# A change to a kernel

A Trainium2 kernel in raw Bass. Each change is traced through the code before it is run; then its result is given, and at the end why.

## The inputs

From the reference program:

~~~python
D_MODEL = 2048
BATCH = 1
SEQ = 256
DEPTH = 1
D_CONV = D_MODEL // 2
CONV_WIDTH = 3
N_HEADS = 16
N_KV_HEADS = 4
HEAD_DIM = 64
D_ATTN = N_HEADS * HEAD_DIM
D_KV = N_KV_HEADS * HEAD_DIM
WINDOW = 128
BLOCK = 128
ROPE_THETA = 10000.0
N_BRANCH = 2
D_FF = 5632
EPS = 1e-6
SPLIT_SIZES = (D_CONV, D_CONV, D_CONV, D_ATTN, D_KV, D_KV, D_MODEL, D_MODEL)
SPLIT_POINTS = tuple(int(p) for p in np.cumsum(SPLIT_SIZES)[:-1])
D_IN_PROJ = int(sum(SPLIT_SIZES))
D_MIX = D_MODEL
CONV_CH = D_MIX // 2
N_Q_HEADS = (D_MIX - CONV_CH) // HEAD_DIM
N_KV_HEADS_2 = 2
GQA_GROUP = N_Q_HEADS // N_KV_HEADS_2
ATTN_CH = N_Q_HEADS * HEAD_DIM
KV_CH = N_KV_HEADS_2 * HEAD_DIM
IN_COLS = 2 * CONV_CH + ATTN_CH + 2 * KV_CH
CONV_K = 31
ROT_DIM = HEAD_DIM // 4
ROPE_THETA_2 = 500000.0
N_KEYS = 128
N_EXPERTS = N_KEYS * N_KEYS
PEER_HEADS = 8
PEER_KEY_DIM = 256
PEER_HALF = PEER_KEY_DIM // 2
PEER_TOPK = 16
PEER_CHUNK = 128
_drawn_inputs = setup_inputs
def setup_inputs(seed=0):
    out = dict(first_inputs(seed))
    for name, value in second_inputs(seed + 1).items():
        if name != "x":
            out[name + "_2"] = value
    return out
def setup_inputs(seed=0):
    import zlib
    import numpy as np
    out = dict(_drawn_inputs(seed))
    spreads = {}
    factors = {'b_gate': 4.656,
     'sink_logits': 8.0,
     'norm1_g_2': 2.89,
     'conv_ln_g_2': 13.504,
     'conv_ln_b_2': 13.058,
     'q_norm_g_2': 7.602,
     'k_norm_g_2': 8.0,
     'attn_sinks_2': 164.902,
     'conv_dw_b_2': 6.001,
     'norm2_g_2': 5.788}
    for name, (base, spread) in spreads.items():
        noise = np.random.default_rng([zlib.crc32(name.encode()), seed]).standard_normal(out[name].shape)
        drawn = base * np.exp(spread * noise) if base else spread * noise
        out[name] = __import__('jax').numpy.asarray(drawn.astype(out[name].dtype))
    for name, factor in factors.items():
        out[name] = (out[name] * factor).astype(out[name].dtype)
    return out
~~~

## The kernel

This version passes the check below. Parts that the changes do not touch are left out, as marked.

~~~python
from contextlib import ExitStack
import numpy as np
import concourse.bass as bass
from concourse import mybir
F32 = mybir.dt.float32
F32R = mybir.dt.float32r
BF16 = mybir.dt.bfloat16
I32 = mybir.dt.int32
U32 = mybir.dt.uint32
ALU = mybir.AluOpType
ACT = mybir.ActivationFunctionType
AX = mybir.AxisListType
D = 2048
S = 256
# ... lines 15 to 18 left out
CONSTS = {}
PARAMS = {}
def _columns(table, sizes):
    at = 0
    for name, n in sizes:
# ... lines 24 to 40 stand in the diff
    put("mask1", np.where(np.abs(k - q) <= 128, 0.0, -1e30))
    put("mask2", np.where((k <= q) & (q - k < 128), 0.0, -1e30))
    inv = np.float32(10000.0) ** (-np.arange(32, dtype=np.float32) / np.float32(32))
    ang = (q.astype(np.float32) * inv[None, None, :]).astype(np.float32)
    put("cos", np.concatenate([np.cos(ang), np.cos(ang)], -1))
    put("sin", np.concatenate([-np.sin(ang), np.sin(ang)], -1))
    invf = np.float32(500000.0) ** (-np.arange(0, 16, 2, dtype=np.float32) / np.float32(16))
    put("invf", np.tile(invf, (128, 1)))
    put("iota", np.tile(np.arange(128), (128, 1)))
    return c
def transforms():
    n = 288
    def wave(f, s):
        ang = 2.0 * np.pi * ((np.asarray(f)[:, None] * np.asarray(s)[None, :]) % n) / n
        return np.cos(ang), -np.sin(ang)
    low, high, last = np.arange(128), np.arange(128, 144), np.arange(144, 145)
    def forward(s):
        (lr, li), (hr, hi), (er, _) = wave(low, s), wave(high, s), wave(last, s)
# ... lines 59 to 64 left out
    for t in range(2):
        lr, li, one, other, _, _ = forward(128 * t + np.arange(128))
        part("in")[:, 322 * t:322 * t + 322] = np.concatenate([lr, li, one, other]).T
    lr, li, _, _, same, cross = forward(30 - np.arange(31))
    part("weights")[0:31] = np.concatenate([lr, li, same, cross]).T
    lr, li, one, _, _, _ = forward(np.arange(256))
# ... lines 71 to 73 left out
    back[66, 2] = 1.0
    return d.astype(np.float32)
class Plan:
# ... lines 77 to 86 stand in the diff
    "res1": (0, 2, 2), "ffn_sum": (0, 1, 6), "ffn_spread": (1, 3, 0),
    "f": (0, 1, 2), "taps1": (0, 2, 4), "silu": (0, 1, 0), "glu": (0, 1, 2), "glu_half": (0, 1, 2),
    "d": (0, 0, 2), "dl": (0, 4, 4), "gains": (0, 0, 1), "rot": (0, 0, 3), "rot_sin": (0, 2, 2),
# ... lines 90 to 102 left out
PE_, ACT_, DVE_ = range(3)
TAKEN = {
    "q": ((DVE_, 7),), "kv": ((DVE_, 8), (ACT_, 2)), "ct": ((DVE_, 1),), "pr": ((DVE_, 1),), "cb": ((DVE_, 1),),
    "ga": ((DVE_, 2),), "ya": ((DVE_, 2),), "gt": ((DVE_, 2),), "yb": ((DVE_, 2),), "res1": ((DVE_, 2),),
    "f": ((DVE_, 1),), "d": ((DVE_, 2),), "dl": ((DVE_, 2),), "h2": ((DVE_, 2),), "q2": ((DVE_, 2),),
    "o2": ((DVE_, 2),), "o2_last": ((DVE_, 2),), "wq": ((ACT_, 2),), "wq_both": ((DVE_, 1),), "us": ((DVE_, 1),), "x": ((DVE_, 1),),
    "y": ((DVE_, 2),),
}
THIRDS = (range(0, 4), range(4, 8), range(8, 11))
def third_of(q):
    return next(n for n, th in enumerate(THIRDS) if q in th)
def plan():
    p = Plan()
    p.steps, p.units, p.unit_of = [], [], []
    p.pair, p.last, p.first, p.before, p.prior, p.previous = {}, {}, {}, {}, {}, {}
    p.bank, p.freed = {}, {}
    def emit(*step):
        p.steps.append(step)
# ... lines 121 to 160 left out
    def prepare(n):
        while divided[0] <= min(n, len(p.units) - 1):
            i = divided[0]
            divided[0] += 1
            land(i + NRAW - 1)
            emit("divide", i)
    background, beside, evacuations = [], [], []
# ... lines 168 to 183 left out
        for _ in range(n):
# ... lines 185 to 206 left out
    def product(step_, n, halfway=None):
# ... lines 208 to 214 left out
        both = step_[0] in ("f", "x", "us", "wq_both", "ct", "pr", "cb")
        for u in range(n):
# ... lines 217 to 220 left out
            prepare(len(p.unit_of) + look[0])
            emit("mm", len(p.unit_of))
            p.unit_of.append((step_, u, u == 0, u == n - 1))
# ... lines 224 to 229 left out
    turn = [0]
    holder = [None] * 4
    held = set()
    def spare(step_, r, *by):
        while turn[0] % 4 in held:
            turn[0] += 1
        i = turn[0] % 4
        turn[0] += 1
        p.bank[step_, r], p.freed[step_, r] = i, holder[i] or ()
        holder[i] = tuple((eng, of, k) for eng, of, k in by)
        return i
    def spare_two(step_, *by):
        turn[0] += turn[0] % 2
# ... lines 243 to 248 stand in the diff
        if s == 2:
            yield
        me = ("turn", s, g)
# ... lines 252 to 259 stand in the diff
            for g in range(2):
                me = ("att_q", n, t, g)
                spare(me, 0, (ACT_, me, 1))
                emit(*me)
                yield
            me = ("att_k", n, t)
            spare(me, 0, (DVE_, me, 1))
            emit(*me)
            yield
# ... lines 269 to 275 stand in the diff
            spare(me, 0, (DVE_, me, 1))
            if seen[qt] == 2:
                spare(me, 1, (ACT_, me, 1))
            emit(*me)
        def values(qt, half):
            me = ("att_value", n, qt, half)
            spare(me, 0, (DVE_, me, 1))
# ... lines 283 to 287 left out
        for qt in range(2):
            emit("att_sink", n, qt)
            yield
            emit("att_exp", n, qt, 0)
            yield
            emit("att_exp", n, qt, 1)
# ... lines 294 to 296 left out
            for g in range(4):
                if g < 2:
                    emit("att_exp", n, qt, g + 2)
# ... lines 300 to 313 left out
    def keep_busy(r):
        spare(("busy", r), 0, (PE_, ("busy", r), 1))
        emit("busy", r)
# ... lines 317 to 327 left out
    emit("ident")
# ... lines 329 to 332 left out
    emit("load", 2)
    land(4)
    emit("load", 3)
# ... lines 336 to 350 stand in the diff
        emit("q", g)
    product(("kv",), 8)
    emit("kv")
    background.append(attention(1, (2, 2)))
# ... lines 355 to 360 left out
    emit("gain", 0)
# ... lines 362 to 369 left out
    def mixed(js):
        for j in js:
            me = ("mix", j)
            for t in range(2):
                spare(me, t, (DVE_, me, t + 1))
# ... lines 375 to 524 left out
        me = ("n2_turn", q)
# ... lines 526 to 532 left out
    for _ in turned_scaled(0):
# ... lines 534 to 550 left out
        me = ("keys", g)
# ... lines 552 to 564 left out
        background.extend(choose(t, g) for t in range(2))
# ... lines 566 to 596 left out
        me = ("tables",)
# ... lines 598 to 682 left out
class Waits:
    def __init__(self, e):
        self.e, self.passed = e, {}
    def wait_ge(self, sem, value):
        if self.passed.get(id(sem), 0) < value:
            self.passed[id(sem)] = value
            self.e.wait_ge(sem, value)
# ... lines 690 to 692 left out
def _program(nc, a, out, ctx):
    PLAN = plan()
    UNIT, GROUP_OF, LAST, FIRST = PLAN.units, PLAN.unit_of, PLAN.last, PLAN.first
    def sem(name):
        return ctx.enter_context(nc.semaphore(name))
# ... lines 698 to 706 left out
    CONST = at("CONST", [128, N_CONST])
# ... lines 708 to 713 left out
    RES = at("RES", [128, 2, D])
    UN = at("UN", [128, 2, D])
    gb_at = base[0]
    GB = at("GB", [128, D])
# ... lines 718 to 720 left out
    XX = at("XX", [128, 16, 2, S], F32R)
    XH, XL = XX[:, :, 0, :], XX[:, :, 1, :]
# ... lines 723 to 777 left out
    PS = ctx.enter_context(nc.psum_tensor("PS", [128, 4096], F32))
    def bank(i):
        return PS[:, 512 * i:512 * i + 512]
    def const(name):
        o, n = CONSTS[name]
        return CONST[:, o:o + n]
    def par(name, i, n=1):
        o, _ = PARAMS[name]
        return PAR[:, o + i:o + i + n]
    ident = const("ident")
# ... lines 788 to 812 left out
    ATT = {
        1: (q_tok, k_tok, V1, QT, KT, RES[:].rearrange("p t (h k) -> p (t h) k", k=256),
            UN[:].rearrange("p t (h k) -> p t h k", k=128), const("mask1"), SINK[:, 0, :], 0, 4, (2, 2)),
        2: (Z2[:, :, 0:1024], KD2, V2, QT, KT2, UN[:].rearrange("p t (h k) -> p (t h) k", k=256), PT2,
            const("mask2"), SINK[:, 1, :], 8, 2, (1, 2)),
    }
    STATS = [[SM[:, o + 16 * j:o + 16 * j + 16] for j in range(5)] for o in (32, 112)]
# ... lines 820 to 838 left out
    def spare(step, r=0):
        return bank(4 + PLAN.bank[step, r])
    def dft(name):
        o, n = DFT[name]
        return DF[:, o:o + n]
# ... lines 844 to 850 stand in the diff
    l_aside = {(c, j): sem(f"l_aside{c}_{j}") for c in (3, 4) for j in range(4)}
    l_back = [sem(f"l_back{j}") for j in range(4)]
    l_pass = [sem(f"l_pass{i}") for i in range(2)]
    l_gates = sem("l_gates")
    l_x, l_ident, l_const, l_par, l_small, l_gb, l_gb1, l_bi, l_gb2, l_keys, l_out = [sem("l_" + n) for n in (
        "x", "ident", "const", "par", "small", "gb", "gb1", "bi", "gb2", "keys", "out")]
    def count(engine, step, k=None):
        return PLAN.start[step][engine] + (COUNTS[step[0]][engine] if k is None else k)
    def P(*step, k=None):
        return count(PE_, step, k)
    def A(*step, k=None):
        return count(ACT_, step, k)
    def V(*step, k=None):
        return count(DVE_, step, k)
    def until_free(step, r=0):
        return [((s_pe, s_act, s_dve)[eng], count(eng, of, k)) for eng, of, k in PLAN.freed[step, r]]
# ... lines 867 to 869 left out
    def multiplied(step, u=None):
# ... lines 871 to 876 left out
    s_half = {step: sem("s_half_" + step[0]) for step in HALVES}
    block = ctx.enter_context(nc.Block())
    @block.sync
    def sync(e):
        w = Waits(e)
# ... lines 882 to 891 stand in the diff
                name, g, u, n = UNIT[j]
                if j >= NRAW:
                    w.wait_ge(s_lo, j - NRAW + 1)
                e.dma_start(RAW[:, j % NRAW, 0:n], a[name][g, u]).then_inc(l_raw[j % NRAW], 16)
            elif kind == "gain" and k[0] == 0:
                w.wait_ge(s_dve, V("cb", 1, 1))
                e.dma_start(GB[:], a["norms"][1].partition_broadcast(128)).then_inc(l_gb, 16)
            elif kind == "again":
                w.wait_ge(s_pe, P("att_turn", 1, 1, 3))
                e.dma_start(RES[:], xin).then_inc(l_x, 16)
            elif kind == "gain" and k[0] == 1:
                w.wait_ge(s_dve, V("turn_mul", 1, 3))
                e.dma_start(GB[:], a["norms"][2].partition_broadcast(128)).then_inc(l_gb, 16)
            elif kind == "gain":
                w.wait_ge(s_dve, V("mix", 3))
                e.dma_start(GB1[:], a["norms"][3].partition_broadcast(128)).then_inc(l_gb1, 16)
# ... lines 908 to 928 left out
            elif kind == "store":
                c = slice(512 * k[0], 512 * k[0] + 512)
                for t in range(2):
                    w.wait_ge(s_dve, V("y", 7, k[0], k=t + 1))
                    e.dma_start(out[128 * t:128 * t + 128, c], RES[:, t, c]).then_inc(l_out, 16)
        w.wait_ge(l_out, 128)
    @block.gpsimd
    def gpsimd(e):
        w = Waits(e)
        for step in PLAN.steps:
            kind, *k = step
# ... lines 940 to 946 stand in the diff
                e.dma_start(QKG[:, 0, :], a["qkg"][0].partition_broadcast(128)).then_inc(l_small, 16)
                e.dma_start(QKG[:, 1, :], a["qkg"][1].partition_broadcast(128)).then_inc(l_small, 16)
                e.dma_start(POSI[:], a["pos"]).then_inc(l_small, 16)
            elif kind == "gate_row":
# ... lines 951 to 955 left out
                e.dma_start(BG[j % 2][:], a["b_gate"][512 * j:512 * j + 512].partition_broadcast(128)).then_inc(
                    l_row[j % 2], 16)
            elif kind == "bias":
                w.wait_ge(s_mm, multiplied(LAST_DOWN))
                e.dma_start(BI, a["b_qkv_2"].partition_broadcast(128)).then_inc(l_bi, 16)
# ... lines 961 to 964 left out
            elif kind == "row2":
# ... lines 966 to 968 left out
                e.dma_start(BR, a["b_conv_2"][512 * n:512 * n + 512].partition_broadcast(128)).then_inc(l_row2, 16)
# ... lines 970 to 972 left out
            elif kind == "keys_in":
                w.wait_ge(s_pe, P("ln_turn", 1))
                e.dma_start(GB[:], a["norms"][4].partition_broadcast(128)).then_inc(l_gb2, 16)
# ... lines 976 to 978 left out
    def tensor(e):
        w = Waits(e)
# ... lines 981 to 987 stand in the diff
                w.wait_ge(s_dve, V("att_value", 1, 1, 1))
            elif kind == "res1":
                w.wait_ge(s_dve, V("mix", j))
            elif kind == "f":
                w.wait_ge(s_dve, V("turn", 1, j))
# ... lines 993 to 995 left out
            elif kind in ("h2", "q2"):
                w.wait_ge(s_dve, V("turn", 2, j))
# ... lines 998 to 1064 left out
        for step in PLAN.steps:
# ... lines 1066 to 1068 left out
            elif kind == "busy":
                w.wait_ge(l_ident, 16)
                for s, n in until_free(step):
                    w.wait_ge(s, n)
                for _ in range(12):
                    m = e.matmul(spare(step)[:, 0:128], ident, ident, start=True, stop=True, skip_group_check=True)
                m.then_inc(s_pe, 1)
            elif kind in ("turn", "n2_turn"):
                q = k[-1]
                for t in range(2):
                    w.wait_ge(s_dve, V(*(("turn_mul", *k) if kind == "turn" else ("n2_mul", q)), k=t + 1))
                    for s, n in until_free(step, t):
                        w.wait_ge(s, n)
                    for j in range(4):
# ... lines 1083 to 1088 stand in the diff
                for t in range(2):
                    for s, n in until_free(step, t):
                        w.wait_ge(s, n)
                    for i in range(4):
                        c = 128 * (4 * j + i)
                        m = e.transpose(spare(step, t)[:, 128 * i:128 * i + 128], GAT[:, t, c:c + 128], ident)
                    m.then_inc(s_pe, 1)
            elif kind in ("first_spread", "ffn_spread"):
                w.wait_ge(s_act, A(kind, k=2))
                for s, n in until_free(step):
                    w.wait_ge(s, n)
                for t in range(2):
                    m = e.matmul(spare(step)[:, 128 * t:128 * t + 128], const("mean"), RD[:, t, :], start=True,
                                 stop=True, skip_group_check=True)
                m.then_inc(s_pe, 1)
            elif kind in ("att_q", "att_k"):
                q_in, k_in, nkv = ATT[k[0]][0], ATT[k[0]][1], ATT[k[0]][10]
                w.wait_ge(s_dve, V("kv") if k[0] == 1 else V("hn6", 1))
                for s, n in until_free(step):
                    w.wait_ge(s, n)
                b = spare(step)
                if kind == "att_q":
                    for j in range(4):
                        c = 128 * (4 * k[2] + j)
                        m = e.transpose(b[:, 128 * j:128 * j + 128], q_in[:, k[1], c:c + 128], ident)
# ... lines 1114 to 1117 left out
            elif kind == "att_score":
                a_, qt, g = k
                _, _, _, qc, kc, _, _, _, _, _, nkv, seen = ATT[a_]
                n_k = 128 * seen[qt]
                w.wait_ge(s_act, A("att_q", a_, 1, 1))
                w.wait_ge(s_dve, V("att_k", a_, 1))
# ... lines 1124 to 1133 left out
            elif kind in ("att_turn", "att_turn_one"):
                a_, qt, g = k
                sc, seen = ATT[a_][5], ATT[a_][11]
# ... lines 1137 to 1144 left out
            elif kind == "att_value":
                a_, qt, half = k
                _, _, v_tok, _, _, _, pt, _, _, _, nkv, seen = ATT[a_]
                per = 8 // nkv
                w.wait_ge(s_act, A("kv") if a_ == 1 else A("hn0", 1))
                turned = "att_turn" if seen[qt] == 2 else "att_turn_one"
                w.wait_ge(s_dve, V(turned, a_, qt, 2 * half + 1))
                if seen[qt] == 2:
                    w.wait_ge(s_act, A(turned, a_, qt, 2 * half + 1))
# ... lines 1154 to 1267 left out
    def scalar(e):
        w = Waits(e)
        def copy(dst, src, scale=None):
            return e.activation(dst, src, ACT.Copy) if scale is None else e.activation(dst, src, ACT.Copy, scale=scale)
        for step in PLAN.steps:
            kind, *k = step
            if kind == "divide":
# ... lines 1275 to 1279 left out
                copy(HI[:, i % NHI, 0:n], RAW[:, i % NRAW, 0:n]).then_inc(s_hi, 1)
# ... lines 1281 to 1285 left out
            elif kind in ("turn", "n2_turn"):
                q = k[-1]
                if kind == "n2_turn":
                    w.wait_ge(s_mm, multiplied(("h2", 3)))
                elif k[0]:
                    w.wait_ge(s_mm, multiplied(("gt", 3) if k[0] == 1 else ("f", 10, 1, 1)))
# ... lines 1292 to 1297 stand in the diff
                w.wait_ge(l_xq[g], 16)
                for t in range(2):
                    e.activation(junk0[:, t, c], RES[:, t, c], ACT.Square, accum_out=SSQ[:, t, g:g + 1]).then_inc(s_act, 1)
# ... lines 1301 to 1309 left out
            elif kind in ("first_spread", "ffn_spread"):
                if kind == "first_spread":
                    w.wait_ge(l_const, 16)
# ... lines 1313 to 1315 left out
                for t in range(2):
                    copy(RD[:, t, :], ident, y1[:, t:t + 1]).then_inc(s_act, 1)
                w.wait_ge(s_pe, P(kind))
                copy(RS[:], spare(step)[:, 0:S], 1024.0).then_inc(s_act, 1)
            elif kind == "kv":
                w.wait_ge(s_dve, V("first_sum"))
                for t in range(2):
                    w.wait_ge(s_mm, multiplied(step))
                    w.wait_ge(s_dve, V("kv", k=3 + 5 * t))
                    copy(V1[:, t, :], banks(step)[t][:, 256:512], SM[:, 12 + t:13 + t]).then_inc(s_act, 1)
            elif kind == "att_q":
                a_, t, g = k
                w.wait_ge(s_pe, P(*step))
                copy(ATT[a_][3][:, 4 * g:4 * g + 4, 128 * t:128 * t + 128], four(spare(step)), 0.125).then_inc(s_act, 1)
# ... lines 1330 to 1333 left out
            elif kind == "att_exp":
                a_, qt, g = k
                sc, n = ATT[a_][5], 128 * ATT[a_][11][qt]
                _, ng, _, rsum, _ = STATS[qt]
                w.wait_ge(s_dve, V("att_sink", a_, qt, k=2))
# ... lines 1339 to 1341 left out
            elif kind == "att_div":
                a_, qt, g = k
                sc, n = ATT[a_][5], 128 * ATT[a_][11][qt]
                rd = STATS[qt][4]
                w.wait_ge(s_dve, V("att_exp", a_, qt, g))
                for h in range(4 * g, 4 * g + 4):
                    copy(sc[:, h, 0:n], sc[:, h, 0:n], rd[:, h:h + 1]).then_inc(s_act, 1)
            elif kind == "att_turn":
# ... lines 1350 to 1352 left out
                w.wait_ge(s_dve, V("att_k", a_, 1))
                w.wait_ge(s_pe, P(*step, k=2))
                copy(ATT[a_][6][:, 1, 4 * g:4 * g + 4, :], four(spare(step, 1))).then_inc(s_act, 1)
# ... lines 1356 to 1363 left out
            elif kind == "cw":
# ... lines 1365 to 1367 left out
                for c in range(4):
                    copy(CT[:, c, :], PR[:, c, :], par("cw1", 3 * (4 * half + c) + 1)).then_inc(s_act, 1)
            elif kind in ("ct", "pr", "cb"):
# ... lines 1371 to 1374 left out
                copy(BF[:], halves(step)[:, :, 1, :]).then_inc(s_act, 1)
                if kind == "cb":
# ... lines 1377 to 1379 left out
                    copy(FH[:, n:n + 2, :], CT[:, 2 * i:2 * i + 2, :]).then_inc(s_act, 1)
# ... lines 1381 to 1386 left out
            elif kind == "mix":
# ... lines 1388 to 1390 left out
                for t in range(2):
                    w.wait_ge(s_pe, P(*step, k=t + 1))
                    copy(FH[:, n:n + 4, 128 * t:128 * t + 128], four(spare(step, t))).then_inc(s_act, 1)
# ... lines 1394 to 1402 left out
            elif kind in ("f", "x", "us", "wq_both"):
# ... lines 1404 to 1413 left out
                copy(BF[:] if kind == "f" else BP[:], halves(step)[:, :, 1, :]).then_inc(s_act, 1)
# ... lines 1415 to 1427 left out
            elif kind == "glu":
# ... lines 1429 to 1431 left out
                copy(blocks(FH, q - THIRDS[n][0]), GV[q % 2][:]).then_inc(s_act, 1)
            elif kind == "glu_half":
# ... lines 1434 to 1436 left out
                copy(blocks(FH, q - THIRDS[2][0])[:, 2 * b:2 * b + 2], GV[q % 2][:, 2 * b:2 * b + 2]).then_inc(s_act, 1)
            elif kind == "dl":
                g = k[1]
                c = slice(512 * g, 512 * g + 512)
                for t in range(2):
# ... lines 1442 to 1444 left out
                    e.activation(JUNK[:, t, :], RES[:, t, c], ACT.Square, accum_out=SSQ[:, t, g:g + 1]).then_inc(s_act, 1)
# ... lines 1446 to 1519 left out
            elif kind == "keys":
                g, = k
                w.wait_ge(s_dve, V("att_value", 2, 1, 1))
                for t in range(2):
                    w.wait_ge(s_pe, P("keys", g, k=t + 1))
                    copy(SUB[:, t, 4 * g:4 * g + 4, :], four(spare(step, t))).then_inc(s_act, 1)
# ... lines 1526 to 1530 left out
            elif kind == "gates_out":
# ... lines 1532 to 1536 left out
                for i in range(2):
                    copy(GM[i][:, :, 8 * blk:8 * blk + 8], src[:, 16 * i:16 * i + 16]).then_inc(s_act, 1)
                if blk >= 2:
                    w.wait_ge(l_pass[blk % 2], 16 * (blk // 2))
                copy(PASS[:, blk % 2].rearrange("p i (k s) -> p (i k) s", s=8), src[:, 32:64]).then_inc(s_act, 1)
# ... lines 1542 to 1546 left out
            elif kind == "first_mul":
# ... lines 1548 to 1550 left out
                copy(blocks(GM[0], j), blocks(UF, j)).then_inc(s_act, 1)
            elif kind == "second_mul":
                j, = k
                w.wait_ge(s_dve, V("second_mul", j, k=1))
                copy(blocks(FH, j), HB[:]).then_inc(s_act, 1)
            elif kind == "split_up":
# ... lines 1557 to 1559 left out
                copy(blocks(FH, j), blocks(GM[2] if c == 0 else GM[0], j)).then_inc(s_act, 1)
            elif kind == "split_aside":
# ... lines 1562 to 1564 left out
                copy(blocks(FH, j), HB[:]).then_inc(s_act, 1)
# ... lines 1566 to 1571 left out
            elif kind == "weigh":
# ... lines 1573 to 1575 left out
                copy(blocks(FH, j), HB[:]).then_inc(s_act, 1)
    @block.vector
    def vector(e):
# ... lines 1579 to 1581 left out
        def rstd(step, n, ss, inv_n, v, y):
            e.tensor_scalar(v, ss, inv_n, EPS, ALU.mult, ALU.add).then_inc(s_dve, 1)
# ... lines 1584 to 1590 left out
            e.scalar_tensor_tensor(out=y, in0=ss, scalar=1.5, in1=y, op0=ALU.add, op1=ALU.mult).then_inc(s_dve, 1)
        def rope(step, n, dst, src, t, nh, before):
# ... lines 1593 to 1603 left out
            e.tensor_tensor(dst, dst, z, ALU.add).then_inc(s_dve, 1)
        def taps(step, n, dst, src, name, c):
            e.scalar_tensor_tensor(out=dst[:, 1:S], in0=src[:, 0:S - 1], scalar=par(name, 3 * c), in1=dst[:, 1:S],
                                   op0=ALU.mult, op1=ALU.add).then_inc(s_dve, 1)
            w.wait_ge(s_dve, V(*step, k=n + 1))
            e.scalar_tensor_tensor(out=dst[:, 0:S - 1], in0=src[:, 1:S], scalar=par(name, 3 * c + 2),
                                   in1=dst[:, 0:S - 1], op0=ALU.mult, op1=ALU.add).then_inc(s_dve, 1)
# ... lines 1611 to 1614 left out
        NEG = -3.0e38
        def best(step, n, v, idx, s):
# ... lines 1617 to 1620 left out
            e.match_replace(s, v[:, 0:8], s, NEG).then_inc(s_dve, 1)
# ... lines 1622 to 1632 left out
        def candidates(step, n, h):
            sh = [128, 16, 16]
            e.tensor_tensor(CAND[:, h], v16[:, 32 * h:32 * h + 16].unsqueeze(2).to_broadcast(sh),
                            v16[:, 32 * h + 16:32 * h + 32].unsqueeze(1).to_broadcast(sh), ALU.add).then_inc(s_dve, 1)
# ... lines 1637 to 1639 left out
        def pick(step, n, t, g, side, op, bits):
# ... lines 1641 to 1646 left out
            e.tensor_tensor(CANE[:], first16.unsqueeze(1).to_broadcast([128, 16, 16, 2]),
                            which.rearrange("p (q j) -> p q j", j=2).unsqueeze(2).to_broadcast([128, 16, 16, 2]),
                            ALU.is_equal).then_inc(s_dve, 1)
            w.wait_ge(s_dve, V(*step, k=n + 3))
            for h in range(2):
                e.tensor_tensor(c5[:, h], c5[:, h], f5[:, h, side].unsqueeze(1).to_broadcast([128, 8, 16, 2]),
                                ALU.mult).then_inc(s_dve, 1)
            w.wait_ge(s_dve, V(*step, k=n + 5))
            e.tensor_reduce(half.rearrange("p (q j) -> p q j", j=2), CANE[:].rearrange("p q m j -> p q j m"), AX.X,
                            ALU.add).then_inc(s_dve, 1)
# ... lines 1657 to 1664 left out
        for step in PLAN.steps:
# ... lines 1666 to 1671 left out
            elif kind == "one":
                e.memset(SM[:, 24:25], 1.0).then_inc(s_dve, 1)
            elif kind == "turn_mul":
# ... lines 1675 to 1684 stand in the diff
                else:
                    w.wait_ge(s_act, A("dl", 2, g))
                    w.wait_ge(s_dve, V("gains"))
                    w.wait_ge(s_dve, V("dl", 2, g))
                for t in range(2):
                    e.tensor_tensor(UN[:, t, c], RES[:, t, c], gb[:, c], ALU.mult).then_inc(s_dve, 1)
            elif kind in ("turn", "n2_turn"):
                q = k[-1]
                for t in range(2):
# ... lines 1694 to 1699 stand in the diff
                w.wait_ge(s_dve, V(kind, k=1))
                rstd(step, 1, ss1, 1.0 / D, v1, y1)
            elif kind == "first_cos":
                w.wait_ge(l_const, 16)
                w.wait_ge(s_dve, V("first_sum"))
                for i, name in enumerate(("cos", "sin")):
                    raw = const(name).rearrange("p (t c) -> p t c", t=2)
                    for t in range(2):
                        e.tensor_scalar(CSY[:, i, t, :], raw[:, t, :], y1[:, t:t + 1], None,
                                        ALU.mult).then_inc(s_dve, 1)
            elif kind == "first_spread":
                w.wait_ge(s_act, A("first_spread"))
# ... lines 1712 to 1718 stand in the diff
                    rope(step, 4 * t, q_tok[:, t, 512 * g:512 * g + 512].rearrange("p (h d) -> p h d", d=64),
                         banks(step)[t].rearrange("p (h d) -> p h d", d=64), t, 8,
                         V("q", g, k=4) if t else V("q", 0) if g else 0)
# ... lines 1722 to 1729 left out
            elif kind == "att_k":
                a_, t = k
                nkv = ATT[a_][10]
                w.wait_ge(s_pe, P(*step))
                e.tensor_copy(ATT[a_][4][:, 0:nkv, 128 * t:128 * t + 128],
                              spare(step)[:, 0:128 * nkv].rearrange("p (k s) -> p k s", k=nkv)).then_inc(s_dve, 1)
# ... lines 1736 to 1742 stand in the diff
                    w.wait_ge(s_pe, P(turned, a_, 0, g))
                elif a_ == 1:
# ... lines 1745 to 1756 stand in the diff
                sink = ATT[a_][8]
                w.wait_ge(l_small, 80)
                w.wait_ge(s_dve, V("att_score", a_, qt, 3))
                e.tensor_tensor(mx, mx, sink, ALU.max).then_inc(s_dve, 1)
                w.wait_ge(s_dve, V(*step, k=1))
                e.tensor_scalar(ng, mx, -1.0, None, ALU.mult).then_inc(s_dve, 1)
                e.tensor_tensor(es, sink, mx, ALU.subtract).then_inc(s_dve, 1)
            elif kind == "att_exp":
                a_, qt, g = k
                _, _, es, rsum, rd = STATS[qt]
                c = slice(4 * g, 4 * g + 4)
                w.wait_ge(s_act, A("att_sink", a_, qt))
                w.wait_ge(s_act, A(*step))
                e.tensor_tensor(rd[:, c], rsum[:, c], es[:, c], ALU.add).then_inc(s_dve, 1)
# ... lines 1771 to 1784 left out
            elif kind in ("ct", "pr", "cb"):
# ... lines 1786 to 1788 left out
                e.tensor_tensor(BF[:], halves(step)[:, :, 0, :], BF[:], ALU.add).then_inc(s_dve, 1)
                if kind == "ct":
# ... lines 1791 to 1796 left out
                    e.tensor_tensor(CT[:, c, :], BF[:], RR[:].unsqueeze(1).to_broadcast([128, 2, S]), ALU.mult).then_inc(s_dve, 1)
# ... lines 1798 to 1808 left out
            elif kind == "cw":
# ... lines 1810 to 1814 left out
                e.tensor_tensor(CT, CT, RS[:].unsqueeze(1).to_broadcast([128, 4, S]), ALU.mult).then_inc(s_dve, 1)
            elif kind in ("ga", "gt"):
# ... lines 1817 to 1821 left out
                for t in range(2):
                    e.scalar_tensor_tensor(out=dst[:, t, :], in0=banks(step)[t], scalar=y1[:, t:t + 1], in1=BG[j % 2][:],
                                           op0=ALU.mult, op1=ALU.add).then_inc(s_dve, 1)
# ... lines 1825 to 1831 left out
            elif kind == "yb":
# ... lines 1833 to 1841 left out
                e.tensor_tensor(d, d, GT[:], ALU.add).then_inc(s_dve, 1)
# ... lines 1843 to 1849 left out
            elif kind in ("res1", "d", "dl", "o2", "o2_last", "y"):
# ... lines 1851 to 1856 left out
                for t in range(2):
# ... lines 1858 to 1861 left out
                    e.tensor_tensor(RES[:, t, c], banks(step)[t], RES[:, t, c], ALU.add).then_inc(s_dve, 1)
                if kind == "dl":
                    w.wait_ge(l_gb, 32)
                    w.wait_ge(s_pe, P("turn", 1, 3))
                    w.wait_ge(s_dve, V("dl", 2, g, k=2))
                    for t in range(2):
                        e.tensor_tensor(UN[:, t, c], RES[:, t, c], GB[:, c], ALU.mult).then_inc(s_dve, 1)
            elif kind == "f":
# ... lines 1870 to 1872 left out
                e.tensor_tensor(z, halves(step)[:, :, 0, :], BF[:], ALU.add).then_inc(s_dve, 1)
                w.wait_ge(s_act, A("ffn_spread"))
                w.wait_ge(s_dve, V(*step, k=1))
                e.tensor_tensor(z, z, RS[:].unsqueeze(1).to_broadcast([128, 2, S]), ALU.mult).then_inc(s_dve, 1)
            elif kind == "x":
                c, j, _ = k
                w.wait_ge(s_act, A(*step))
                w.wait_ge(s_dve, V("weigh", c, j - 1) if j else V("weigh", c - 1, 3) if c > 5 else V("split_aside", 4, 3))
                e.tensor_tensor(HB[:, 2 * k[2]:2 * k[2] + 2, :], halves(step)[:, :, 0, :], BP[:],
                                ALU.add).then_inc(s_dve, 1)
            elif kind == "wq_both":
# ... lines 1884 to 1887 left out
                e.tensor_tensor(QH[g % 2][:, 2 * i:2 * i + 2, :], halves(step)[:, :, 0, :], BP[:], ALU.add).then_inc(s_dve, 1)
            elif kind == "us":
# ... lines 1890 to 1895 left out
                e.tensor_tensor(UPS[c][:, 4 * j + 2 * i:4 * j + 2 * i + 2, :], halves(step)[:, :, 0, :],
                                BP[:], ALU.add).then_inc(s_dve, 1)
# ... lines 1898 to 2055 left out
            elif kind == "ln_mean":
                w.wait_ge(s_act, A("conv_out", 3))
                e.tensor_reduce(lmu, LSUM, AX.X, ALU.add).then_inc(s_dve, 1)
# ... lines 2059 to 2071 left out
            elif kind == "n2_mul":
                w.wait_ge(l_gb2, 16)
                w.wait_ge(s_dve, V("n2_sum"))
                for t in range(2):
                    scaled(UN, y1, GB, k[0], t).then_inc(s_dve, 1)
# ... lines 2077 to 2080 left out
            elif kind == "cand0":
                t, g = k
                w.wait_ge(s_dve, V("best", t, g, 3))
                e.tensor_copy(twice, i16.unsqueeze(2).to_broadcast([128, 64, 2])).then_inc(s_dve, 1)
                e.tensor_copy(first16, const("iota")[:, 0:16].unsqueeze(2).to_broadcast([128, 16, 2])).then_inc(s_dve, 1)
# ... lines 2086 to 2088 left out
            elif kind == "pick0":
# ... lines 2090 to 2093 left out
                e.tensor_tensor(dd, v2, v2[:, :, 0:1].to_broadcast([128, 2, 16]), ALU.subtract).then_inc(s_dve, 1)
# ... lines 2095 to 2098 left out
            elif kind == "gate":
# ... lines 2100 to 2102 left out
                e.tensor_reduce(sm, dd, AX.X, ALU.add).then_inc(s_dve, 1)
# ... lines 2104 to 2106 left out
                e.tensor_tensor(dd, dd, sm.unsqueeze(2).to_broadcast([128, 2, 16]), ALU.mult).then_inc(s_dve, 1)
            elif kind == "tables":
                w.wait_ge(s_pe, P("tables"))
                e.tensor_copy(KEYS2[:], const("iota").unsqueeze(2).to_broadcast([128, 128, 2])).then_inc(s_dve, 1)
                for t in range(2):
# ... lines 2112 to 2118 left out
                    e.tensor_tensor(r1, pairs_of(b[:, 0:128]), tg[0], ALU.subtract).then_inc(s_dve, 1)
# ... lines 2120 to 2122 left out
                    e.tensor_tensor(r2, r1, tg[1], ALU.subtract).then_inc(s_dve, 1)
                    w.wait_ge(s_dve, V("tables", k=n + 5))
                    e.tensor_copy(tg[2], r2).then_inc(s_dve, 1)
            elif kind == "onehot":
# ... lines 2127 to 2135 left out
                e.tensor_tensor(OH2[:, i], KEYS2[:].unsqueeze(1).to_broadcast([128, 4, 128, 2]),
                                second.to_broadcast([128, 4, 128, 2]), ALU.is_equal).then_inc(s_dve, 1)
                e.tensor_tensor(eq[:, i], KEYS2[:, 32 * r:32 * r + keys, :].unsqueeze(1).to_broadcast([128, 4, keys, 2]),
                                first.to_broadcast([128, 4, keys, 2]), ALU.is_equal).then_inc(s_dve, 1)
                w.wait_ge(s_dve, V("onehot", r, blk, k=2))
                e.tensor_tensor(goh[:, i], eq[:, i].unsqueeze(2).to_broadcast([128, 4, 3, keys, 2]),
                                TG[:, qs].unsqueeze(3).to_broadcast([128, 4, 3, keys, 2]), ALU.mult).then_inc(s_dve, 1)
            elif kind == "gates_side":
# ... lines 2144 to 2148 left out
                for i in range(2):
                    e.tensor_reduce(GM[PLACE[2 * r + i]][:, :, 8 * blk:8 * blk + 8], src[:, 16 * i:16 * i + 16], AX.X,
                                    ALU.add).then_inc(s_dve, 1)
# ... lines 2152 to 2203 left out
def _columns_of(v):
    v = v.reshape(v.shape[:-1] + (v.shape[-1] // 128, 128))
    return np.moveaxis(np.moveaxis(v, -1, 0), -1, 1).reshape(128, -1)
def kernel(**inputs):
    import concourse.bacc as _bacc
    from concourse.bass_utils import run_bass_kernel_spmd as _run
    g = {k: np.asarray(v) for k, v in inputs.items()}
# ... lines 2211 to 2217 stand in the diff
        "dft": transforms(),
        "conv_w": g["conv_dw_w_2"],
        "conv_b": g["conv_dw_b_2"].reshape(1, 1024),
        "b_conv_2": g["b_in_2"][:2048].reshape(2, 4, 256).transpose(1, 0, 2).reshape(-1),
        "norms": np.stack([g["norm_mix_g"][0], g["norm_ffn_g"][0], g["norm_final_g"], g["norm1_g_2"],
# ... lines 2223 to 2257 left out
~~~

## The check

Each version is built for the chip and then run in the instruction-level simulator with its race detector on. The run must end, and the outputs must be finite and agree with the reference within bounds. A version can fail by a data race, a semaphore race, a deadlock, NaN or inf, wrong values, a read of memory that it has not written, or a refusal by the build. The simulator fills memory that was never written with NaN and refuses most reads of bytes that still belong to an earlier tile. The race detector takes semaphore waits and drains, with what follows from them, as order. Queue order serves between TensorE's matmuls and transposes, except in the row-tile case below; on another engine it does not order a compute instruction's write after an earlier compute instruction's read, whatever the distance. It also counts as data races, when nothing orders them, two engines on one PSUM bank and 32-partition quadrant, reads included; two matmuls from different row tiles of one tiling mode into one bank and quadrant; and two Pool instructions in which different Q7 cores both read or both write the same 16 partitions, the cores being counted from each operand's start partition. A wait on an engine's compute instruction covers its earlier compute instructions. Most reads of SBUF or PSUM bytes last written under another tensor's name are refused, padding included.

## Change 1, to the kernel above

~~~diff
--- before.py
+++ after.py
@@ -24,17 +24,18 @@
         table[name] = (at, n)
         at += n
     return at
-N_CONST = _columns(CONSTS, [("ident", 128), ("mean", 128), ("mask1", 512), ("mask2", 512), ("cos", 128),
+N_CONST = _columns(CONSTS, [("ident", 128), ("gain", 16), ("mean", 128), ("mask1", 512), ("mask2", 512), ("cos", 128),
                             ("sin", 128), ("invf", 8), ("iota", 128)])
 N_PARAM = _columns(PARAMS, [("cw1", 24), ("fw", 264), ("fb", 88), ("lng", 8), ("lnb", 8)])
 DFT = {}
 N_DFT = _columns(DFT, [("in", 644), ("weights", 322), ("out", 768)])
-def constants():
+def constants(gain):
     c = np.zeros((128, N_CONST), np.float32)
     def put(name, a):
         at, n = CONSTS[name]
         c[:, at:at + n] = np.asarray(a, np.float32).reshape(128, n)
     put("ident", np.eye(128))
+    put("gain", _columns_of(gain))
     put("mean", np.full((128, 128), 1.0 / 1024))
     q = np.arange(256).reshape(2, 128).T[:, :, None]
     k = np.arange(256)[None, None, :]
@@ -77,10 +78,10 @@
     pass
 COUNTS = {
     "one": (0, 0, 1), "root": (0, 1, 0), "busy": (1, 0, 0),
-    "turn_mul": (0, 0, 2), "turn": (2, 2, 2),
+    "turn_mul": (0, 0, 2), "turn": (2, 2, 2), "first_turn": (1, 2, 2),
     "first_sq": (0, 2, 0), "first_sum": (0, 1, 6), "first_cos": (0, 0, 4), "first_spread": (1, 3, 1),
     "q": (0, 0, 8), "kv": (0, 2, 10),
-    "att_q": (1, 1, 0), "att_k": (1, 0, 1), "att_score": (2, 0, 3), "att_sink": (0, 1, 3), "att_exp": (0, 4, 2),
+    "att_q": (1, 1, 0), "att_k": (1, 0, 1), "att_score": (2, 0, 4), "att_sink": (0, 1, 3), "att_exp": (0, 4, 2),
     "att_div": (0, 4, 0), "att_turn": (2, 1, 1), "att_turn_one": (1, 0, 1), "att_value": (1, 1, 1),
     "ct": (0, 1, 2), "pr": (0, 1, 2), "cw": (0, 4, 9), "cb": (0, 2, 3),
     "ga": (0, 2, 2), "ya": (0, 0, 2), "gt": (0, 2, 2), "yb": (0, 0, 3), "mix": (2, 2, 2),
@@ -243,6 +244,21 @@
         i = spare(step_, 0, *by)
         i2 = spare(step_, 1, *by)
         assert i % 2 == 0 and i2 == i + 1
+    def first_turned(g, r):
+        me = ("first_turn", g, r)
+        spare(me, 0, (DVE_, me, 2))
+        emit(*me)
+    def first_inputs():
+        for g in range(1, 4):
+            for r in range(2):
+                first_turned(g, r)
+            yield
+            if g > 1:
+                emit("first_sq", g - 2)
+                yield
+        for g in range(2, 4):
+            emit("first_sq", g)
+        yield
     def turned(s, g):
         emit("turn_mul", s, g)
         yield
@@ -252,8 +268,6 @@
         for t in range(2):
             spare(me, t, (DVE_, me, t + 1))
         emit(*me)
-        if s == 0 and g:
-            emit("first_sq", g)
         yield
     def attention(n, seen):
         for t in range(2):
@@ -269,7 +283,7 @@
         def score(qt, g):
             me = ("att_score", n, qt, g)
             for r in range(2):
-                spare(me, r, (DVE_, me, r + 1))
+                spare(me, r, (DVE_, me, 2 * r + 2))
             emit(*me)
         def turn_over(qt, g):
             me = ("att_turn" if seen[qt] == 2 else "att_turn_one", n, qt, g)
@@ -336,15 +350,12 @@
     emit("small")
     emit("one")
     emit("root", 0)
-    quarters = [turned(0, q) for q in range(4)]
     keep_busy(0)
-    for _ in quarters[0]:
-        pass
     keep_busy(1)
-    prepare(1)
-    emit("first_sq", 0)
-    next(quarters[1])
-    beside.extend(quarters[1:])
+    for r in range(2):
+        first_turned(0, r)
+        prepare(r)
+    beside.append(first_inputs())
     beside.append(first_scale())
     for g in range(2):
         product(("q", g), 8)
@@ -844,7 +855,6 @@
     s_hi, s_lo, s_mm = sem("s_hi"), sem("s_lo"), sem("s_mm")
     s_pe, s_act, s_dve = sem("s_pe_step"), sem("s_act_step"), sem("s_dve_step")
     l_xq = [sem(f"l_x{q}") for q in range(4)]
-    l_gq = [sem(f"l_g{q}") for q in range(4)]
     l_row = [sem(f"l_row{i}") for i in range(2)]
     l_dft, l_cw, l_cb, l_row2 = sem("l_dft"), sem("l_cw"), sem("l_cb"), sem("l_row2")
     l_raw = [sem(f"l_raw{i}") for i in range(NRAW)]
@@ -882,10 +892,9 @@
         for step in PLAN.steps:
             kind, *k = step
             if kind == "ident":
-                e.dma_start(CONST[:, 0:128], a["consts"][:, 0:128]).then_inc(l_ident, 16)
+                e.dma_start(CONST[:, 0:144], a["consts"][:, 0:144]).then_inc(l_ident, 16)
             elif kind == "load":
                 c = slice(512 * k[0], 512 * k[0] + 512)
-                e.dma_start(GB[:, c], a["norms"][0, c].partition_broadcast(128)).then_inc(l_gq[k[0]], 16)
                 e.dma_start(RES[:, :, c], xin[:, :, c]).then_inc(l_xq[k[0]], 16)
             elif kind == "land":
                 j, = k
@@ -940,7 +949,7 @@
             if kind == "small":
                 for q in range(4):
                     w.wait_ge(l_xq[q], 16)
-                e.dma_start(CONST[:, 128:N_CONST], a["consts"][:, 128:N_CONST]).then_inc(l_const, 16)
+                e.dma_start(CONST[:, 144:N_CONST], a["consts"][:, 144:N_CONST]).then_inc(l_const, 16)
                 e.dma_start(PAR[:], a["params"]).then_inc(l_par, 16)
                 e.dma_start(SINK[:, 0, :], a["sinks"][0].partition_broadcast(128)).then_inc(l_small, 16)
                 e.dma_start(SINK[:, 1, :], a["sinks"][1].partition_broadcast(128)).then_inc(l_small, 16)
@@ -981,7 +990,7 @@
         def operand_ready(step, k):
             kind, j = step[0], k // 4
             if kind in ("q", "kv", "ct", "pr", "cb", "ga", "gt"):
-                w.wait_ge(s_dve, V("turn", 0, j))
+                w.wait_ge(s_dve, V("first_turn", j, k % 4 // 2))
             elif kind == "ya":
                 w.wait_ge(s_dve, V("cb", j - 2, k % 4 // 2))
             elif kind == "yb":
@@ -1083,6 +1092,18 @@
                         c = 128 * (4 * q + j)
                         m = e.transpose(spare(step, t)[:, 128 * j:128 * j + 128], UN[:, t, c:c + 128], ident)
                     m.then_inc(s_pe, 1)
+            elif kind == "first_turn":
+                q, r = k
+                w.wait_ge(l_ident, 16)
+                w.wait_ge(l_xq[q], 16)
+                for s, n in until_free(step):
+                    w.wait_ge(s, n)
+                for i in range(2):
+                    c = 128 * (4 * q + 2 * r + i)
+                    for t in range(2):
+                        o = 256 * i + 128 * t
+                        m = e.transpose(spare(step)[:, o:o + 128], RES[:, t, c:c + 128], ident)
+                m.then_inc(s_pe, 1)
             elif kind == "mix":
                 j, = k
                 w.wait_ge(s_dve, V("yb", j))
@@ -1292,6 +1313,14 @@
                 for t in range(2):
                     w.wait_ge(s_pe, P(*step, k=t + 1))
                     copy(XH[:, 4 * q:4 * q + 4, 128 * t:128 * t + 128], four(spare(step, t))).then_inc(s_act, 1)
+            elif kind == "first_turn":
+                q, r = k
+                w.wait_ge(l_ident, 16)
+                w.wait_ge(s_pe, P(*step))
+                for i in range(2):
+                    c = 4 * q + 2 * r + i
+                    copy(XH[:, c, :], spare(step)[:, 256 * i:256 * i + 256],
+                         const("gain")[:, c:c + 1]).then_inc(s_act, 1)
             elif kind == "first_sq":
                 g, = k
                 c = slice(512 * g, 512 * g + 512)
@@ -1675,10 +1704,7 @@
                 s, g = k
                 c = slice(512 * g, 512 * g + 512)
                 gb = GB1 if s == 2 else GB
-                if s == 0:
-                    w.wait_ge(l_xq[g], 16)
-                    w.wait_ge(l_gq[g], 16)
-                elif s == 1:
+                if s == 1:
                     w.wait_ge(s_pe, P("att_value", 1, 1, 1))
                     w.wait_ge(l_gb, 16)
                     w.wait_ge(s_dve, V("res1", g))
@@ -1694,6 +1720,15 @@
                     h, l = (z[:, 4 * q:4 * q + 4, 128 * t:128 * t + 128] for z in (XH, XL))
                     w.wait_ge(s_act, A(*step, k=t + 1))
                     rest(l, four(spare(step, t)), h).then_inc(s_dve, 1)
+            elif kind == "first_turn":
+                q, r = k
+                w.wait_ge(l_ident, 16)
+                w.wait_ge(s_act, A(*step))
+                for i in range(2):
+                    c = 4 * q + 2 * r + i
+                    e.scalar_tensor_tensor(out=XL[:, c, :], in0=spare(step)[:, 256 * i:256 * i + 256],
+                                           scalar=const("gain")[:, c:c + 1], in1=XH[:, c, :].bitcast(F32),
+                                           op0=ALU.mult, op1=ALU.subtract).then_inc(s_dve, 1)
             elif kind in ("first_sum", "ffn_sum", "n2_sum"):
                 w.wait_ge(s_act, {"first_sum": A("first_sq", 3), "ffn_sum": A("res1", 3), "n2_sum": A("o2_last", 3)}[kind])
                 e.tensor_reduce(ss1, SSQ[:, :, 0:4], AX.X, ALU.add).then_inc(s_dve, 1)
@@ -1712,7 +1747,7 @@
                 e.tensor_tensor(RR[:], RS[:], RS[:], ALU.mult).then_inc(s_dve, 1)
             elif kind == "q":
                 g, = k
-                w.wait_ge(s_pe, P("turn", 0, 3))
+                w.wait_ge(s_dve, V("first_turn", 3, 1))
                 w.wait_ge(s_dve, V("first_cos"))
                 w.wait_ge(s_mm, multiplied(step))
                 for t in range(2):
@@ -1736,7 +1771,6 @@
             elif kind == "att_score":
                 a_, qt, g = k
                 sc, mask, n = ATT[a_][5], ATT[a_][7], 128 * ATT[a_][11][qt]
-                s4 = sc.rearrange("p (h r) k -> p h r k", r=2)
                 mx = STATS[qt][0]
                 if qt:
                     turned = "att_turn" if ATT[a_][11][0] == 2 else "att_turn_one"
@@ -1745,12 +1779,10 @@
                     w.wait_ge(s_act, A("first_sq", 3))
                 for r in range(2):
                     w.wait_ge(s_pe, P(*step, k=r + 1))
-                    e.tensor_tensor(s4[:, 2 * g:2 * g + 2, r, 0:n],
-                                    spare(step, r)[:, 0:2 * n].rearrange("p (h k) -> p h k", k=n),
-                                    mask[:, 256 * qt:256 * qt + n].unsqueeze(1).to_broadcast([128, 2, n]),
-                                    ALU.add).then_inc(s_dve, 1)
-                w.wait_ge(s_dve, V(*step, k=2))
-                e.tensor_reduce(mx[:, 4 * g:4 * g + 4], sc[:, 4 * g:4 * g + 4, 0:n], AX.X, ALU.max).then_inc(s_dve, 1)
+                    for j in range(2):
+                        h = 4 * g + 2 * j + r
+                        e.tensor_tensor_reduce(sc[:, h, 0:n], spare(step, r)[:, n * j:n * j + n], mask[:, 256 * qt:256 * qt + n],
+                                               1.0, NEG, ALU.add, ALU.max, mx[:, h:h + 1]).then_inc(s_dve, 1)
             elif kind == "att_sink":
                 a_, qt = k
                 mx, ng, es = STATS[qt][0:3]
@@ -2211,7 +2243,7 @@
     w2 = g["w_in_2"]
     d = {
         "x": g["x"].reshape(S, D),
-        "consts": constants(),
+        "consts": constants(g["norm_mix_g"][0]),
         "params": np.concatenate([
             _columns_of(g["conv_a_w"][0]), _columns_of(g["ffn_conv_w"][0]), _columns_of(g["ffn_conv_b"][0]),
             _columns_of(g["conv_ln_g_2"]), _columns_of(g["conv_ln_b_2"])], axis=1),
~~~

### Trace

1. The diff, hunk by hunk.
 - CONSTS gains "gain" (16 columns at 128); `constants(gain)` fills it with `_columns_of(gain)`.
 - COUNTS: new `"first_turn": (1, 2, 2)`; `att_score` goes to `(2, 0, 4)`.
 - Plan: new `first_turned` and `first_inputs`; `turned` loses its `first_sq` line; `score` frees its bank at `2 * r + 2`; the start uses `first_turned(0, r)` and `beside.append(first_inputs())`.
 - `l_gq` is removed. The ident DMA covers columns 0:144, the gpsimd DMA 144:N_CONST, and the first GB load goes.
 - `operand_ready` waits on first_turn. New PE, ACT and DVE branches touch RES, one spare bank, XH and XL.
 - `turn_mul` loses s == 0. The DVE `q` branch waits on `V("first_turn", 3, 1)`.
 - `att_score` on DVE becomes four `tensor_tensor_reduce`. The host passes `norm_mix_g[0]`.

2. Is the gain in the right place when first read? `_columns_of` turns 2048 values into (16,128), then (128,16), so entry [p, c] is v[128c+p]. The columns run ident 0:128, gain 128:144, mean from 144. One DMA brings 0:144 and raises `l_ident` to 16; ACT and DVE both run `w.wait_ge(l_ident, 16)` before `const("gain")`. The remainder starts at 144, so no column is missed or written twice. Printed readers use `const(name)`, which follows the table. CONST grows by 64 bytes.

3. Index check of the transposes. For q=0, r=0: chunks 0 and 1, RES columns 0 and 128, bank columns 0, 128 (chunk 0, t=0,1) and 256, 384. For q=2, r=1: c = 128*(8+2+i), chunks 10 and 11. For q=3, r=1: chunks 14 and 15, the last ending at RES column 2048. ACT reads `[256*i : 256*i+256]` into `XH[:, 4q+2r+i, :]`, which is 256 tokens wide; DVE uses the same c. After transposition the channel is the partition, so the [128,1] gain column is the right scale. XH is the rounded product and XL is product minus XH. This is the same split of x*g as before, with the multiplication moved behind the transpose.

4. Operands. ACT reads PSUM with a pointer scale. DVE has one PSUM tensor, one SBUF tensor and an SBUF pointer scalar, all at partition 0. The Trainium skill's PSUM page allows VectorE one tensor input from PSUM and warns that a second reads as zeros; here the second tensor is XH in SBUF. XH is written by ACT under tensor XX, and DVE waits `A(*step)` before reading it. The operands are legal.

5. Spare banks. busy 0 and 1 take slots 0 and 1; first_turn (0,0), (0,1), (1,0), (1,1), (2,0), (2,1), (3,0), (3,1) take 2, 3, 0, 1, 2, 3, 0, 1. Can PE write slot 2 for (2,0) while ACT still reads it for (0,0)? PE waits for DVE count 2 of (0,0). DVE started that pair after `A(*step)`, which is both ACT copies. ACT itself starts after `P(*step)`, one increment on the last of four transposes; the tensor engine page says matmuls complete in program order. No two engines share a bank here. Eight slots are consumed, as with four two-bank turns, so the later rotation and the parity used by `spare_two` are unchanged.

6. Can mm wait for a first_turn that comes later in the PE queue? q has 8 units over 16 chunks, two chunks each; unit 0 needs (0,0), unit 1 (0,1), unit 2 (1,0), unit 4 (2,0), unit 6 (3,0). Both r of quarter 0 are emitted before the product. `first_inputs` then yields quarter 1 on advance 1, quarter 2 on advance 2, quarter 3 on advance 4. The old list, with quarter 1 primed, gave quarter 1 on advance 1, quarter 2 no sooner than 3, and quarter 3 no sooner than 5. Each quarter arrives no later than before.

7. Does `first_scale` still precede `emit("q", 0)`? The DVE branch waits `V("first_cos")`, so a later emission would stop DVE on itself. The new generator takes 6 advances: turns 1, turns 2, sq 0, turns 3, sq 1, sq 2 and 3. The old one took 5, plus whatever exhausted generators cost. At worst `first_scale` starts one advance later. The drain loop and `first_scale` are left out, so whether that margin exists cannot be settled; nothing printed shows a failure. `first_sum` waits `A("first_sq", 3)`, and `first_scale` is appended after `first_inputs` on the list.

8. RES is now read by PE. Does a later write overtake the transposes? The first writer is attention 1's `att_score` on DVE, into RES. It waits `P(*step, k=r+1)`, which lies after all first_turns in the PE stream and covers them; `A("first_sq", 3)` covers the ACT reads. The `again` DMA waits on `att_turn` 1,1,3, later still. The first reads wait `l_xq[q]`. Ordered.

9. Removed `turn_mul` s == 0: UN and GB lose their first writes. UN is read in attention 1 as PT, and att_turn writes slot 0 on DVE and slot 1 on ACT for heads 4g to 4g+3, g 0 to 3, so all 16 heads have data. Under the name GB, it is next loaded by gain 0 before its next printed reader, which waits `l_gb`. The first GB DMA went together with its semaphore and its waits, so no printed wait on `l_gq` remains.

10. The `q` branch used to wait `P("turn", 0, 3)`; does the new wait still cover PE? V of first_turn (3,1) follows A, which follows P of the same step, so it covers the transposes and the ACT reads. Left-out lines that name ("turn", 0, ...) cannot be inspected.

11. `att_score`. Old heads were `s4[2g+j, r]`, head 4g+2j+r; the new h is the same number. Bank r, columns n*j to n*j+n, match the old (h k) view, for n = 256 and for 128. The op is add with the mask, then max from NEG = -3.0e38, below the -1e30 mask, so each row's maximum is the true one. NEG is assigned in `vector` before the step loop. `tensor_tensor_reduce` has one PSUM and one SBUF input and an fp32 [128,1] accumulator; the positional order reads as scale, initial value, op0, op1, accumulator.

12. Counts and order there: r=0 ends at increment 2, r=1 at 4; `spare` frees at 2 and 4, and COUNTS says 4. `att_sink` waits `V("att_score", a_, qt, 3)`, full count, so all 16 mx columns have landed. The removed wait on k=2 served only the removed reduce. Does the second attention overwrite mx or sc while an earlier read runs? P of its score follows PE's `V("att_k", 2, 1)`, which covers attention 1's DVE sink reads; the sc of qt=1 still waits on P of the turns of qt=0. Closed.

13. Any repeated increments? `first_turn` on PE increments once for (1), ACT twice, DVE twice, matching `(1, 2, 2)`. `operand_ready` for k=15 waits V("first_turn", 3, 1), whose two XL writes cover chunks 14 and 15; kv, ct and the other consumers use the same formula.

14. Weighing: no fault in the printed lines. The riskiest new access is PE reading RES directly before the scores overwrite it, closed by `w.wait_ge(s_pe, P(*step, k=r + 1))`. What remains open is the one-advance delay of `first_scale` and left-out references to the old turn; a self-wait on DVE would be the first failure there. A pass is forecast.

Verdict before the run: it passes the check (chance of passing: 77 in 100).

### Result

The version passed the check.

## Why change 1 passed

A near version failed with a data race:

~~~text
PsumBankConflict: PSUM bank conflict (core 0): DVE READ(PS) and the earlier Activation READ(PS) both use PSUM bank 6, partitions 0-31, and nothing orders them: the earlier instruction is Activation instruction #3 and engine DVE is only synchronized with Activation instructions through #2.
Prior Instruction I-21192 : ACT Activation out=[dt.float32r@XX_62_set+512:[[8192, 128], [1, 256]]] in=[dt.float32@PS_set+3328:[[4096, 128], [1, 256]], 0, dt.float32@CONST_49_set+129:[[1688, 128], [1, 1]], 0] func=ActivationFunctionType.Copy  update:S[s_act_step]++1
[cut]
~~~

From that version to this one (the hunks that bear on the fault; 6 others are left out):

~~~diff
--- before.py
+++ after.py
@@ -1310,10 +1315,10 @@
                     copy(XH[:, 4 * q:4 * q + 4, 128 * t:128 * t + 128], four(spare(step, t))).then_inc(s_act, 1)
             elif kind == "first_turn":
-                q, = k
+                q, r = k
                 w.wait_ge(l_ident, 16)
-                for i in range(4):
-                    c = 4 * q + i
-                    w.wait_ge(s_pe, P(*step, k=i // 2 + 1))
-                    copy(XH[:, c, :], spare(step, i // 2)[:, 256 * (i % 2):256 * (i % 2) + 256],
+                w.wait_ge(s_pe, P(*step))
+                for i in range(2):
+                    c = 4 * q + 2 * r + i
+                    copy(XH[:, c, :], spare(step)[:, 256 * i:256 * i + 256],
                          const("gain")[:, c:c + 1]).then_inc(s_act, 1)
             elif kind == "first_sq":
@@ -1717,10 +1722,10 @@
                     rest(l, four(spare(step, t)), h).then_inc(s_dve, 1)
             elif kind == "first_turn":
-                q, = k
+                q, r = k
                 w.wait_ge(l_ident, 16)
-                for i in range(4):
-                    c = 4 * q + i
-                    w.wait_ge(s_act, A(*step, k=i + 1))
-                    e.scalar_tensor_tensor(out=XL[:, c, :], in0=spare(step, i // 2)[:, 256 * (i % 2):256 * (i % 2) + 256],
+                w.wait_ge(s_act, A(*step))
+                for i in range(2):
+                    c = 4 * q + 2 * r + i
+                    e.scalar_tensor_tensor(out=XL[:, c, :], in0=spare(step)[:, 256 * i:256 * i + 256],
                                            scalar=const("gain")[:, c:c + 1], in1=XH[:, c, :].bitcast(F32),
                                            op0=ALU.mult, op1=ALU.subtract).then_inc(s_dve, 1)
~~~

The easiest break is ACT and DVE reading one spare bank together. Each `first_turn` fills one bank with two 256-column blocks; ACT copies both into XH and DVE then reads both for XL. `w.wait_ge(s_act, A(*step))` placed ahead of the DVE loop waits for both ACT copies, so ACT has left the bank before DVE enters. On the other side, PE refills a slot only after DVE's count 2, through `spare(me, 0, (DVE_, me, 2))`.

The near version waited per chunk: `w.wait_ge(s_act, A(*step, k=i + 1))`. At i = 0 DVE needed only ACT's first copy. The message agrees: DVE is synchronized through Activation instruction #2, while #3 still reads PS+3328 = 6·512+256, the second half of bank 6, with CONST column 129 (the gain of chunk 1). The DVE instruction is cut; likely it is the i = 0 read of columns 0 to 255. Disjoint columns do not help. The task's check counts two engines on one PSUM bank and quadrant as a race, reads included. The Trainium skill's PSUM page likewise says a ScalarE read with a VectorE read raises `PSUM_COLLISION`. On a chip this version is not run.

The trace in hindsight. The forecast was right. Step 5 decided it: "DVE started that pair after `A(*step)`, which is both ACT copies" is the order the near version lacked. Its slot count holds too: (0,0) in slot 2 is bank 6, the bank in the message. The closing step ranked the RES read as riskiest, but step 5 had closed the bank sharing.

Step 7 left the start of `first_scale` open, because the drain loop is left out; the pass shows no deadlock there. The pass also settles in the simulator the unseen references to the old turn (step 10) and the `tensor_tensor_reduce` argument order, which step 11 read from position. Step 6 rested on an unprinted advance schedule and two chunks per unit.

To carry over. When ACT and DVE both read one PSUM bank in turn, check that the second engine waits for the first engine's last read of the whole bank, not for the read of the matching columns.
